# A change to a kernel

A Trainium2 kernel in raw Bass. Each change is traced through the code before it is run; then its result is given, and at the end why.

## The inputs

From the reference program:

~~~python
D_MODEL = 1024
BATCH = 1
SEQ = 256
DEPTH = 2
N_EVEN = (DEPTH + 1) // 2
N_ODD = DEPTH // 2
D_HYENA = D_MODEL // 2
HYENA_ORDER = 2
SHORT_CONV = 3
FILTER_EMB = 33
FILTER_ORDER = 64
DECAY_FAST_PCT = 0.3
DECAY_SLOW_PCT = 1.5
DECAY_TARGET = 1e-2
HEAD_DIM = 64
N_Q_HEADS = (D_MODEL - D_HYENA) // HEAD_DIM
N_KV_HEADS = 2
WINDOW = 128
BLOCK = 128
D_IN0 = (HYENA_ORDER + 1) * D_HYENA + (N_Q_HEADS + 2 * N_KV_HEADS) * HEAD_DIM
RWKV_HEAD = 64
RWKV_HEADS = D_MODEL // RWKV_HEAD
LORA_W = 64
LORA_A = 64
LORA_G = 160
GN_EPS = 64e-5
D_FF = 2816
NORM_EPS = 1e-6
kernel_name = 'hybrid_hyena_swa_rwkv7_macaron_encoder'
~~~

The reference program's inputs, by name, type and shape:

~~~text
x: float32 [1, 256, 1024]
ffn1_norm: float32 [2, 1024]
ffn1_wg: float32 [2, 1024, 2816]
ffn1_wu: float32 [2, 1024, 2816]
ffn1_wd: float32 [2, 2816, 1024]
mix_norm: float32 [2, 1024]
ffn2_norm: float32 [2, 1024]
ffn2_wg: float32 [2, 1024, 2816]
ffn2_wu: float32 [2, 1024, 2816]
ffn2_wd: float32 [2, 2816, 1024]
ab_w_in: float32 [1, 1024, 2304]
ab_conv_w: float32 [1, 3, 1536]
ab_conv_b: float32 [1, 1536]
hy_f1_w: float32 [1, 33, 64]
hy_f1_b: float32 [1, 64]
hy_f2_w: float32 [1, 64, 64]
hy_f2_b: float32 [1, 64]
hy_f3_w: float32 [1, 64, 64]
hy_f3_b: float32 [1, 64]
hy_f4_w: float32 [1, 64, 1024]
hy_sin_freq: float32 [1, 64]
hy_bias: float32 [1, 512]
attn_q_norm: float32 [1, 64]
attn_k_norm: float32 [1, 64]
attn_sink: float32 [1, 8]
ab_w_out: float32 [1, 1024, 1024]
rw_mu: float32 [1, 6, 1024]
rw_w_r: float32 [1, 1024, 1024]
rw_w_k: float32 [1, 1024, 1024]
rw_w_v: float32 [1, 1024, 1024]
rw_w_o: float32 [1, 1024, 1024]
rw_w0: float32 [1, 2, 1024]
rw_w1: float32 [1, 2, 1024, 64]
rw_w2: float32 [1, 2, 64, 1024]
rw_a0: float32 [1, 2, 1024]
rw_a1: float32 [1, 2, 1024, 64]
rw_a2: float32 [1, 2, 64, 1024]
rw_g1: float32 [1, 1024, 160]
rw_g2: float32 [1, 160, 1024]
rw_k_k: float32 [1, 1024]
rw_k_a: float32 [1, 1024]
rw_r_k: float32 [1, 16, 64]
rw_ln_w: float32 [1, 1024]
rw_ln_b: float32 [1, 1024]
~~~

## The kernel

This version passes the check below. Parts that the changes do not touch are left out, as marked.

~~~python
import math
from contextlib import ExitStack
import numpy as np
import concourse.bass as bass
from concourse import mybir
P = 128
C = 1024
L = 256
CT = C // P
F = 2816
FT = F // P
HT = 4
NQ, NKV, HD = 8, 2, 64
LORA_G = 160
CH = 64
NCH = L // CH
NU = 2 * NCH
BLK = CT * P
# ... lines 19 to 23 left out
MIX1_ORDER = "k0 k1 k2 k3 k4 k5 k6 k7 r0 r1 r2 l0 r3 r4 l1 r5 r6 l2 r7 v0 l3 v1 v2 x0 v3 v4 x1 v5 v6 v7".split()
# ... lines 25 to 34 left out
OUT_AT = [(0, 0), (0, 1), (0, 2), (1, 0), (1, 1), (2, 0), (2, 1), (2, 2)]
O_AT = [(0, 2), (1, 0), (1, 1), (1, 2), (2, 0), (2, 1), (3, 0), (3, 1)]
# ... lines 37 to 47 left out
    COL[_n] = _at
    _at += _w
NPAR = _at
# ... lines 51 to 57 stand in the diff
    CC[_n] = _at
    _at += _w
NCONST = _at
# ... lines 61 to 69 left out
def build(nc, io):
    fp32 = mybir.dt.float32
# ... lines 72 to 77 left out
    with ctx:
        def sb(name, shape, dt=fp32):
            return ctx.enter_context(nc.sbuf_tensor(name, shape, dt))
        def sem(name):
            return ctx.enter_context(nc.semaphore(name))
# ... lines 83 to 105 left out
        bank = [gu_bank[:, i // 2, i % 2, :] for i in range(4)]
# ... lines 107 to 110 left out
        DN = bank[4:8]
        def pcol(name, i=0):
            return par[:, COL[name] + i:COL[name] + i + 1]
        def ccols(name, n, off=0):
            return cst[:, CC[name] + off:CC[name] + off + n]
# ... lines 116 to 122 left out
        par_full, feat_full, x_full, ones_full, fw_full, win_full, dft_full, rest_full = (
            sem(f"{n}_full") for n in "par feat x ones fw win dft rest".split())
# ... lines 125 to 141 left out
        def split_hi(act, s, slot=None, uses=None, whole=True):
            slot = s % 2 if slot is None else slot
            cut, _ = parts(s)
            act.wait_ge(raw_full[slot], 16 * (s // 2 + 1) if uses is None else uses)
# ... lines 146 to 152 left out
        def split_lo(dve, s, slot=None):
            slot = s % 2 if slot is None else slot
            cut, _ = parts(s)
# ... lines 156 to 196 left out
        def project(out_ap, slot, b, inp=None, wait=None):
            xh, xl = inp if inp is not None else (HH, HL)
            for k in range(CT):
                if wait is not None:
# ... lines 201 to 214 left out
        def pe_down(pe, slot, b, par_, first, last=False):
            for m in range(CT):
                dst = DN[m // 2][:, (m % 2) * L:(m % 2) * L + L]
# ... lines 218 to 263 left out
        def pe_ffn(pe, n, s0, q0):
# ... lines 265 to 269 left out
            def step(f, o, first=False):
# ... lines 271 to 281 left out
                pe_down(pe, slot, 2, o, first).then_inc(blocks_done, 1)
# ... lines 283 to 334 left out
        def dve_sums(dve, own, n):
            add = lambda a, b, c: nc.vector.tensor_tensor(a, b, c, ALU.add)
# ... lines 337 to 342 left out
            add(std[:, :], XSQ[:, 0, :], XSQ[:, 1, :]).then_inc(sum_ready, 1)
# ... lines 344 to 351 left out
        def act_ffn(act, n, s0, q0):
# ... lines 353 to 356 left out
            def copy(f, o):
# ... lines 358 to 409 left out
        def dve_ffn(dve, n, s0, q0, own):
# ... lines 411 to 415 left out
            both = rstd[:, :].rearrange("p (o t) -> p o t", o=1).broadcast_to([P, 2, L])
            def sums(f, o):
                dve.wait_ge(gx_ready, q0 + f + 1)
                nc.vector.tensor_tensor(gus[o], gu_bank[:, o, :, 0:L], gus[o], ALU.add).then_inc(gsum_ready, 1)
            def rest(f, o):
# ... lines 421 to 423 left out
                nc.vector.tensor_tensor(gus[o], gus[o], both, ALU.mult).then_inc(gs_ready, 1)
# ... lines 425 to 472 left out
        def dve_residual(dve, s, n, j):
            bank_done(dve, s, n, j)
            nc.vector.scalar_tensor_tensor(
                out=X[:, 2 * j:2 * j + 2, :], in0=DN[j][:, :].rearrange("p (a n) -> p a n", a=2), scalar=0.5,
                in1=X[:, 2 * j:2 * j + 2, :], op0=ALU.mult, op1=ALU.add).then_inc(x_ready, 1)
# ... lines 478 to 481 left out
        at = [0]
# ... lines 483 to 502 left out
        at[0] = HC["window"]
# ... lines 504 to 507 left out
        at[0] = NHC + NFW + 4 * 512
# ... lines 509 to 648 left out
        def dve_filter_window(dve, own, n):
# ... lines 650 to 656 left out
            nc.vector.tensor_tensor(HSD[:, 0, :, :], HFB[:, 0, :, :], HFB[:, 1, :, :], ALU.add).then_inc(flt_sum, 1)
# ... lines 658 to 677 left out
        def pe_mix0(pe):
# ... lines 679 to 721 left out
            def k_swapped():
                pe.wait_ge(qn_ready, 5)
                pe.wait_ge(vt_ready, 1)
                nc.tensor.matmul(bank[7][:, 0:L], ccols("perm", P), KN[:, 0, :], start=True, stop=True).then_inc(ks_done, 1)
# ... lines 726 to 795 left out
            def out(k, m):
                b = (0 if k >= HT else 4) + m // 2
                xh, xl = (AH[:, k - HT, :], AL[:, k - HT, :]) if k >= HT else (HH[:, k, :], HL[:, k, :])
                step, at = OUT_AT[b]
# ... lines 800 to 832 left out
        def dve_out(dve, j):
            dve.wait_ge(blocks_done, 3 * S_OUT + 6 + j)
            nc.vector.tensor_tensor(X[:, 2 * j:2 * j + 2, :], OUTB[j][:, :].rearrange("p (a n) -> p a n", a=2),
                                    X[:, 2 * j:2 * j + 2, :], ALU.add).then_inc(x_ready, 1)
# ... lines 837 to 839 left out
        def act_mix0(act):
            A = nc.scalar.activation
# ... lines 842 to 845 left out
            def first(j):
# ... lines 847 to 905 left out
        def dve_mix0(dve, own):
            tt, stt, ts = nc.vector.tensor_tensor, nc.vector.scalar_tensor_tensor, nc.vector.tensor_scalar
# ... lines 908 to 917 left out
            def evacuate(j):
# ... lines 919 to 922 left out
                tt(u_home(j), u_home(j) if j < 3 else ub(j), rstd[:, :], ALU.mult).then_inc(u_ready, 1)
# ... lines 924 to 935 left out
            def norm():
                dve.wait_ge(bc_done, 1)
                for j in range(5):
# ... lines 939 to 941 left out
                    else:
                        own(ts(UQ[:, j, :], UQ[:, j, :], pcol("k_gain"), HD ** -0.5, ALU.mult, ALU.mult))
                        own.settle()
                        tt(KN[:, 0, :], UQ[:, j, :], half(BCAST[j], j), ALU.mult).then_inc(qn_ready, 1)
# ... lines 946 to 966 left out
            def values(t):
                dve.wait_ge(mix_hh, t + 1)
                tt(AL[:, t, :], bank[2][:, 0:L], AH[:, t, :].bitcast(fp32), ALU.subtract).then_inc(mix_hl, 1)
# ... lines 970 to 1007 left out
            for c in range(HT):
# ... lines 1009 to 1016 left out
                tt(y, y, UC[:, c, :], ALU.mult).then_inc(ym_ready, 1)
                dve_mixed(dve, c, HT)
        at[0] = 0
# ... lines 1020 to 1029 left out
        h_at = at[0]
# ... lines 1031 to 1035 left out
        at[0] = h_at
# ... lines 1037 to 1040 left out
        fixed = [[scan2, CT * L, 0], [work[:, :, :, :].rearrange("p i o t -> p (i o t)"), 8 * L, 0],
                 [arena, ARENA, at[0]]]
        odd = [[scan[:, (2 * n + 1) * 3 * BLK:(2 * n + 2) * 3 * BLK], 3 * BLK, 0] for n in range(2)]
        odd.append([raw[:, 1, :], 3 * BLK, 0])
        def splace(n, pools=None):
            for pool in pools or odd + fixed:
                if pool[2] + n <= pool[1]:
                    pool[2] += n
                    return pool[0][:, pool[2] - n:pool[2]]
            raise ValueError((n, [p[1] - p[2] for p in odd + fixed]))
        def per_unit(n=NU, w=CH, pools=None):
# ... lines 1052 to 1074 stand in the diff
        TMPK = splace(L, front)
        RB = TMPK
        etot = [small[:, 40:48], small[:, 48:56]]
        omk = small[:, 24:24 + CT]
        GH, GL = sb("GH", [P, 2, L], f32r), sb("GL", [P, 2, L], f32r)
        blockones, istack = ccols("blockones", P), ccols("istack", CH)
        def mask64(name, off):
            return ccols(name, CH, off).rearrange("p (o s) -> p o s", o=1).broadcast_to([P, NCH, CH])
        def mask(name, z):
            return ccols(name, P, z * P).rearrange("p (o s) -> p o s", o=1).broadcast_to([P, NCH, P])
        def by_unit(a):
            return a.rearrange("p (u t) -> p u t", t=CH)
# ... lines 1087 to 1095 left out
        kk_sq, kk_ss, kk_max, kk_root, kk_rec, kk_bc, kk_ready = (sem(f"kk_{n}") for n in
                                                                "sq ss max root rec bc ready".split())
        ka_ready, c_ready, e_ready = sem("ka_ready"), sem("c_ready"), sem("e_ready")
        tm_ready, rb_ready, bo_done, bo_read = sem("tm_ready"), sem("rb_ready"), sem("bo_done"), sem("bo_read")
        kd_ready, al_ready, be_ready, vc_ready = sem("kd_ready"), sem("al_ready"), sem("be_ready"), sem("vc_ready")
        tr_done, tr_ready, a_done, a_ready = sem("tr_done"), sem("tr_ready"), sem("a_done"), sem("a_ready")
# ... lines 1102 to 1108 stand in the diff
        gn_mean, gn_sq, gn_ss, gn_root, gn_rec, gn_bc, gn_af, gn_c = (sem(f"gn_{n}") for n in
                                                                      "mean sq ss root rec bc af c".split())
        g_done, gt_ready, gn_n = sem("g_done"), sem("gt_ready"), sem("gn_n")
# ... lines 1112 to 1124 left out
        def pe_row_block(pe, slot, b, outs, i, k, wait=None):
            pe.wait_ge(mx_hl, i + 1)
            for m in range(CT):
                if wait is not None and m % 2 == 0:
# ... lines 1129 to 1209 left out
        def heads(dst, cols, w, x, start=True, stop=True):
            for h in range(2):
                r = slice(HD * h, HD * h + HD)
                last = nc.tensor.matmul(dst[r, cols], w[r], x[r], start=start, stop=stop)
# ... lines 1214 to 1229 stand in the diff
        def pe_bonus(pe, t):
            pe.wait_ge(rb_ready, t + 1)
            nc.tensor.matmul(bank[7][:, 0:L], blockones, RB, start=True, stop=True).then_inc(bo_done, 1)
# ... lines 1233 to 1238 left out
        def pe_tr(pe, p, n, cs):
            src = (VC, by_unit(KD[p]), by_unit(BB[p]))[n]
            for c in cs:
                last = heads(bank[7], at64(c), src[:, c], istack)
            return last
        def pe_r_wait(pe, t, i):
# ... lines 1245 to 1247 left out
            else:
                pe.wait_ge(tr_ready, 3 * t + 3)
                pe.wait_ge(t_ready, 12 * t + 12)
                pe.wait_ge(a_ready, 2 * t + 2)
        def pe_r(pe, p, i, z, value):
            u = units(i)[z]
            if value:
                return heads(bank[4], at64(z), BQ[p][:, u, 0:CH], VTK[p][:, u % NCH], start=i == 0)
            return heads(bank[4], at64(z), AR[p][:, u, 0], SCH[i % 2][:, z], stop=False)
        def pe_r_whole(pe, t, p, i):
            pe_r_wait(pe, t, i)
            for z in range(2):
                if i:
                    pe_r(pe, p, i, z, False)
                last = pe_r(pe, p, i, z, True)
            last.then_inc(r_done, 1)
        def pe_u(pe, t, i):
            pe.wait_ge(r_ready, 4 * t + i + 1)
# ... lines 1266 to 1272 stand in the diff
                return
            pe.wait_ge(uu_ready, 4 * t + i + 1)
            if i:
                heads(bank[4], slice(4 * CH, 6 * CH), istack, SCH[i % 2].rearrange("p z v -> p (z v)"), stop=False)
            for z, u in enumerate(units(i)):
                dst, cols = bank[4], at64(4 + z)
                heads(dst, cols, KTK[p][:, u], VTK[p][:, u % NCH], start=i == 0, stop=False)
                last = heads(dst, cols, BTK[p][:, u], UCH[:, z], start=False, stop=i == 0 or z == 1)
            last.then_inc(s_done, 1)
        def pe_y(pe, t, p, i):
            if i == 0:
# ... lines 1284 to 1287 left out
                for c in range(NCH):
                    heads(bank[6], at64(c), VTK[p][:, c], BSUM[:, c], start=c == 0, stop=False)
            pe.wait_ge(uu_ready, 4 * t + i + 1)
            for z, u in enumerate(units(i)):
                c = u % NCH
                if i:
                    heads(bank[6], at64(c), SCH[i % 2][:, z], AR[p][:, u, 1], start=False, stop=False)
                last = heads(bank[6], at64(c), UCH[:, z], AQ[p][:, u], start=False, stop=i == NCH - 1 and z == 1)
            last.then_inc(y_done, 1)
        ZBANK, DBANK, BQBANK = (bank[0], bank[2]), (bank[1], bank[3]), (bank[5], bank[7])
        def pe_tile(pe, t, p, chunks, ahead):
            q = 1 - p
            beta, kappa = by_unit(BB[p]), by_unit(KD[p])
            pe.wait_ge(al_ready, 2 * t + 2)
# ... lines 1302 to 1316 stand in the diff
                pe.wait_ge(va_read, 2)
            else:
                pe.wait_ge(a_ready, 2 * t)
                pe.wait_ge(bo_read, t)
                pe.wait_ge(gt_ready, t) if t > 1 else None
            for z in range(2):
                for c in range(NCH):
# ... lines 1324 to 1331 stand in the diff
            def update(n, z):
                pe.wait_ge(zb_ready, 10 * t + 2 * n + z + 1)
# ... lines 1334 to 1353 stand in the diff
                zee_wait(n, 1)
                if not ahead and n == 0:
# ... lines 1356 to 1365 stand in the diff
                if step and n == 0:
                    pe_r_whole(pe, t - 1, q, 0)
# ... lines 1368 to 1370 left out
                if n == 0:
                    pe_tr_wait(pe, t, 0)
                    pe_tr(pe, p, 0, range(NCH)).then_inc(tr_done, 1)
# ... lines 1374 to 1390 left out
        def act_operands(act, t, part):
            A, cp = nc.scalar.activation, ACT.Copy
# ... lines 1393 to 1399 left out
            elif part == 1:
                if not (isinstance(t, int) and t == 0):
                    act.wait_ge(tr_done, 3 * t - 2)
                A(VC[:, :, :], tile_of(V, t).rearrange("p (c s) -> p c s", c=NCH), cp).then_inc(vc_ready, 1)
# ... lines 1404 to 1411 left out
        def act_etot(act, t, p):
            A = nc.scalar.activation
            ci = CI[:, :].rearrange("p (z c t) -> p z c t", z=2, c=NCH)
            for z in range(2):
                last = A(etot[p][:, z * NCH:(z + 1) * NCH], ci[:, z, :, (CH - 1) if z == 0 else 0], ACT.Exp, scale=-DECAY)
            last.then_inc(e_ready, 1)
        def act_tr(act, t, p, n):
            act.wait_ge(tr_done, 3 * t + n + 1)
            dst = (VTK, KTK, BTK)[n][p]
            src = bank[7][:, 0:(NCH if n == 0 else NU) * CH].rearrange("p (c s) -> p c s", s=CH)
            nc.scalar.activation(dst[:, :, :], src, ACT.Copy).then_inc(tr_ready, 1)
        def act_s(act, t, p, i):
# ... lines 1424 to 1426 left out
            for z, u in enumerate(units(i)):
                nc.scalar.activation(SCH[(i + 1) % 2][:, z, :], bank[4][:, at64(4 + z)], ACT.Copy, scale=etot[p][:, u:u + 1])\
# ... lines 1429 to 1453 stand in the diff
                    act_tr(act, t, p, n)
                if step:
                    act_s(act, t - 1, q, n)
                if ahead and n in (2, 3):
                    act_operands(act, t + 1, n - 1)
                if ahead and n == 3:
# ... lines 1460 to 1477 stand in the diff
        def dve_sums_in_chunk(dve, own, t):
            if not (isinstance(t, int) and t == 0):
                dve.wait_ge(e_ready, 4 * t)
                dve.wait_ge(al_ready, 2 * t)
            for z in range(2):
                own(nc.vector.tensor_tensor_scan(out=(CI if z == 0 else CE)[:, z * L:(z + 1) * L], data0=ccols("reset", L),
                                                 data1=tile_of(LW, t, z), initial=0.0, op0=ALU.mult, op1=ALU.add))
        def dve_sums_past_chunk(dve, own, t):
            tt, z2 = nc.vector.tensor_tensor, slice(L, 2 * L)
            own.settle()
            own(tt(CE[:, 0:L], CI[:, 0:L], tile_of(LW, t, 0), ALU.subtract))
            p1 = CE[:, z2].rearrange("p (c t) -> p c t", c=NCH)
            own(nc.vector.tensor_copy(small[:, 32:36], p1[:, :, CH - 1]))
            own.settle()
            own(tt(p1, small[:, 32:36].rearrange("p (c o) -> p c o", o=1).broadcast_to([P, NCH, CH]), p1, ALU.subtract))
            own.settle()
            tt(CI[:, z2], CE[:, z2], tile_of(LW, t, 1), ALU.add).then_inc(c_ready, 1)
        def dve_kb(dve, own, t, p):
            tt = nc.vector.tensor_tensor
# ... lines 1497 to 1499 left out
            for z in range(2):
                own(tt(BB[p][:, z * L:(z + 1) * L], tile_of(AG, t, z), tile_of(KK, t), ALU.mult))
                ins = tt(KD[p][:, z * L:(z + 1) * L], KAT[:, z * L:(z + 1) * L], tile_of(K, t), ALU.mult)
# ... lines 1503 to 1514 left out
        def dve_alpha(dve, t, p):
            c4 = lambda a: a.rearrange("p (c t) -> p c t", c=NCH)
            dve.wait_ge(e_ready, 4 * t + 1)
            for z in range(2):
                ins = nc.vector.scalar_tensor_tensor(out=AR[p][:, z * NCH:(z + 1) * NCH, 0, :], in0=c4(tile_of(KK, t)),
# ... lines 1520 to 1522 left out
            for z in range(2):
                ins = nc.vector.tensor_tensor(AR[p][:, z * NCH:(z + 1) * NCH, 1, :], c4(tile_of(R, t)),
                                              c4(E2[:, z * L:(z + 1) * L]), ALU.mult)
            ins.then_inc(al_ready, 1)
        def dve_rc(dve, t, i):
            dve.wait_ge(r_done, 4 * t + i + 1)
            nc.vector.tensor_copy(RCH[:, :, :], bank[4][:, 0:P].rearrange("p (z v) -> p z v", z=2)).then_inc(r_ready, 1)
# ... lines 1530 to 1535 left out
            nc.vector.tensor_scalar(tile_of(R, t), bank[6][:, 0:L], 1.0, None, ALU.mult).then_inc(yt_ready, 1)
        def dve_tile(dve, t, p, chunks, ahead, own):
            tt, q = nc.vector.tensor_tensor, 1 - p
# ... lines 1539 to 1561 stand in the diff
            if chunks:
                dve_rc(dve, t - 1, 0)
            for n in range(len(LEVELS)):
                step = chunks and n < NCH
                if step and n:
                    dve_rc(dve, t - 1, n)
                for z in range(2):
                    if z == 0 and step:
# ... lines 1570 to 1584 stand in the diff
                    dve_sums_past_chunk(dve, own, t + 1)
                if not ahead and n == 0:
                    dve_head_rec(dve, 0)
# ... lines 1588 to 1617 left out
        def pool_last(pool):
            pool.wait_ge(qf_ready, 2 * CT)
            pool.wait_ge(t_ready, 12 * CT)
# ... lines 1621 to 1627 left out
        def pool_operands(pool, t, p, part):
# ... lines 1629 to 1633 left out
            else:
                if not (isinstance(t, int) and t == 0):
                    pool.wait_ge(bo_done, t)
                g(TMPK, KD[p][:, 0:L], KD[p][:, L:2 * L], ALU.add).then_inc(tm_ready, 1)
                pool.wait_ge(tm_ready, t + 1)
                g(KD[p], KD[p], E3, ALU.mult).then_inc(be_ready, 1)
        def pool_tile(pool, t, p, ahead):
            for n in range(len(LEVELS)):
                for z in range(2):
                    if n == 0:
# ... lines 1644 to 1651 stand in the diff
            nc.gpsimd.tensor_tensor(BSUM[:, :, :], BQ[p][:, 0:NCH, CH:P], BQ[p][:, NCH:NU, CH:P], ALU.add).then_inc(bs_ready, 1)
            if ahead:
                for part in range(2):
                    pool_operands(pool, t + 1, 1 - p, part)
        def act_mix1(act):
            A, cp = nc.scalar.activation, ACT.Copy
# ... lines 1658 to 1663 left out
            def hi(i):
# ... lines 1665 to 1667 left out
                A(HH[:, i % 4, :], xi[:, i % 4, :], cp).then_inc(mx_hh, 1)
            def hi_triple(j):
# ... lines 1670 to 1672 left out
                A(TH[:, j % 4, :, :], XT[:, j % 4, :, :], cp).then_inc(xt_hh, 1)
# ... lines 1674 to 1677 left out
            def hidden():
                act.wait_ge(blocks_done, past(LSLOT[3]))
                A(HID[:, 0, :], pair_half(LB, 0), ACT.Tanh).then_inc(hid_ready, 1)
                A(HID[:, 1, :], pair_half(LB, 1), cp).then_inc(hid_ready, 1)
                for i in range(2):
                    act.wait_ge(hid_ready, i + 1)
                    A(PH[:, i, :], HID[:, i, :], cp).then_inc(lr_hi, 1)
# ... lines 1685 to 1695 left out
            for n in range(2, RKV_STEPS):
                if n == 4:
                    act.wait_ge(blocks_done, past(SLOT[CT - 1]))
                    for j in range(4):
                        A(K[:, 2 * j * L:(2 * j + 2) * L], KB[j][:, :], cp).then_inc(k_read, 1)
# ... lines 1701 to 1703 left out
                if n == 7:
                    act.wait_ge(blocks_done, past(SLOT[2 * CT - 1]))
                    for j in range(4):
                        A(R[:, 2 * j * L:(2 * j + 2) * L], RB4[j][:, :], cp).then_inc(rp_read, 1)
# ... lines 1708 to 1717 left out
                if n == 8:
# ... lines 1719 to 1722 left out
                    A(GH[:, :, :], GS[:, :, :], cp).then_inc(lr_hi, 1)
# ... lines 1724 to 1733 left out
            A(V[:, 4 * L:6 * L], VB[2][:, :], cp).then_inc(va_read, 1)
            A(V[:, 2 * L:4 * L], VB[1][:, :], cp).then_inc(va_read, 1)
            act.wait_ge(vd_read, 2)
            A(VC[:, :, :], tile_of(V, 0).rearrange("p (c s) -> p c s", c=NCH), cp).then_inc(vc_ready, 1)
# ... lines 1738 to 1748 left out
        def dve_mix1(dve, own):
            V_ = nc.vector
            tt, ts, stt = V_.tensor_tensor, V_.tensor_scalar, V_.scalar_tensor_tensor
# ... lines 1752 to 1770 left out
            def mix(i):
# ... lines 1772 to 1774 left out
                stt(out=xi[:, i % 4, :], in0=XX[:, k, :], scalar=pcol("mu", SINGLES[i // CT] * CT + k), in1=H[:, k, 1:L + 1],
                    op0=ALU.mult, op1=ALU.add).then_inc(xi_ready, 1)
            def lo(i):
                dve.wait_ge(mx_hh, i + 1)
                tt(HL[:, i % 4, :], xi[:, i % 4, :], HH[:, i % 4, :].bitcast(fp32), ALU.subtract).then_inc(mx_hl, 1)
            def mix_triple(j):
                if j >= 4:
                    dve.wait_ge(xt_hl, j - 3)
                for n in range(3):
                    stt(out=XT[:, j % 4, n, :], in0=XX[:, j, :], scalar=pcol("mu", TRIPLES[n] * CT + j), in1=H[:, j, 1:L + 1],
                        op0=ALU.mult, op1=ALU.add).then_inc(xt_ready, 1)
# ... lines 1786 to 1792 left out
            ts(omk, par[:, COL["k_a"]:COL["k_a"] + CT], -1.0, 1.0, ALU.mult, ALU.add).then_inc(omk_ready, 1)
# ... lines 1794 to 1814 left out
            for n in range(2, RKV_STEPS):
# ... lines 1816 to 1820 left out
                if n == 8:
                    for i in range(2):
                        dve.wait_ge(lr_hi, i + 1)
                        tt(PL[:, i, :], HID[:, i, :], PH[:, i, :].bitcast(fp32), ALU.subtract).then_inc(lr_lo, 1)
# ... lines 1825 to 1839 left out
            tt(GL[:, :, :], GS[:, :, :], GH[:, :, :].bitcast(fp32), ALU.subtract).then_inc(lr_lo, 1)
# ... lines 1841 to 1941 left out
        def act_gate(act, t):
            A = nc.scalar.activation
# ... lines 1944 to 1982 left out
        def dve_center(dve, j):
            dve.wait_ge(gn_mean, j + 1)
            nc.vector.scalar_tensor_tensor(out=ytile(j), in0=bank[6][:, 0:L], scalar=-1.0 / HD, in1=ytile(j),
                                           op0=ALU.mult, op1=ALU.add).then_inc(gn_c, 1)
# ... lines 1987 to 1991 left out
        def dve_normal(dve, own, j):
            tt, y = nc.vector.tensor_tensor, ytile(j)
# ... lines 1994 to 2001 left out
            tt(y, y, GT[:, j, :], ALU.mult).then_inc(ym_ready, 1)
# ... lines 2003 to 2006 left out
        def dve_row_low(dve):
            dve.wait_ge(row_hi, 1)
            dve.wait_ge(qf_ready, 2 * CT)
            dve.wait_ge(t_ready, 12 * CT)
# ... lines 2011 to 2027 left out
        def dve_o(dve, j):
            bank_done(dve, S_O + 3, 3, j)
            nc.vector.tensor_tensor(X[:, 2 * j:2 * j + 2, :], OB[j][:, :].rearrange("p (a n) -> p a n", a=2),
                                    X[:, 2 * j:2 * j + 2, :], ALU.add).then_inc(x_ready, 1)
        @block.sync
        def _(sp):
            def fetch(dst, src, full):
                sp.dma_start(dst, src).then_inc(full, 16)
# ... lines 2036 to 2051 left out
            for first, end in ((2, S_O + 1), (S_O + 3, STEPS)):
                if first == S_O + 3:
# ... lines 2054 to 2057 left out
                    sp.wait_ge(xl_ready, 10 * CT)
                    sp.wait_ge(z_done, 10 * CT - 4)
# ... lines 2060 to 2064 left out
                with sp.Fori(0, n) as i:
                    for u in range(2):
                        sp.wait_ge(lo_ready, 2 * i + (first - 1 + u))
                        sp.wait_ge(lo_last, 2 * i + (first - 1 + u))
# ... lines 2069 to 2078 left out
        def _(pe):
# ... lines 2080 to 2088 left out
        def _(act):
# ... lines 2090 to 2108 left out
        def _(pool):
            pool_ffn(pool, S_FFN[0])
            pool_mix0(pool)
            pool_ffn(pool, S_FFN[1])
            pool_ffn(pool, S_FFN[2])
            split_last(pool, S_RKV)
# ... lines 2115 to 2123 stand in the diff
                    split_last(pool, S_O)
            tiles(pool_step)
            pool_last(pool)
            pool_ffn(pool, S_FFN[3])
        @block.vector
        def _(dve):
# ... lines 2130 to 2145 left out
            dve_mix1(dve, own)
            dve_norm_in(dve, 5, ("ffn2_norm", CT), lambda j: dve_o(dve, j))
            dve_ffn(dve, 5, S_FFN[3], 3 * FT, own)
# ... lines 2149 to 2155 stand in the diff
    put("ident", np.eye(P))
    put("istack", np.tile(np.eye(CH), (2, 1)))
    put("blockones", (r[:, None] // HD == r[None, :] // HD) * 1.0)
    put("ones", np.ones((P, P)))
    for j in range(CT):
        put("sel", (np.arange(16)[None, :] == 2 * j + r[:, None] // HD) * 1.0, 16 * j)
        put("selt", (r[:, None] == 2 * j + r[None, :] // HD) * 1.0, P * j)
    put("perm", (r[:, None] == (r[None, :] + HD) % P) * 1.0)
    t, s = np.arange(CH)[:, None], np.arange(CH)[None, :]
    for z in range(2):
        pair = (t // 2 == s // 2) & ((t > s) if z == 0 else (t < s))
# ... lines 2167 to 2177 stand in the diff
    c = np.zeros((P, NHC), np.float32)
    def put(name, a):
        c[:, HC[name]:HC[name] + 2 * a.shape[1]] = a.reshape(2, P, -1).transpose(1, 0, 2).reshape(P, -1)
    t = np.arange(L, dtype=np.float64)
    theta = 2 * np.pi * (t + 0.5) / (2 * L)
    put("cos", np.cos(t[:, None] * theta[None, :]))
    put("sin", np.sin(t[:, None] * theta[None, :]))
    put("icos", np.cos(theta[:, None] * t[None, :]) / L)
    put("isin", np.sin(theta[:, None] * t[None, :]) / L)
    f32 = np.float32
    tt = (t.astype(f32) / f32(L - 1)).astype(f32)
    deltas = np.abs(np.linspace(math.log(1e-2) / 1.5, math.log(1e-2) / 0.3, 512).astype(f32))
    put("window", np.exp((-tt[:, None] * deltas[None, :]).astype(np.float64)))
    d = np.abs(t[:, None] - t[None, :])
    put("dist", np.where(d <= 128, d, 1e30))
# ... lines 2193 to 2195 left out
    feat = np.concatenate([tt[:, None], np.cos(ang), -np.sin(ang)], axis=1)
    c[:FILTER_EMB, HC["feat"]:HC["feat"] + L] = feat.T
    return c
def _blocks(i):
    st = np.zeros((STEPS, P, 3, BLK), np.float32)
    def col(w, m, width=P):
        b = np.zeros((P, CT, P), np.float32)
# ... lines 2203 to 2216 left out
    for b in range(CT):
        step, at = OUT_AT[b]
        st[S_OUT + step, :, at] = halves(i["ab_w_out"][0], 2 * (b % 4), 1 if b < 4 else 0)
    both = lambda w: np.concatenate([w[0], w[1]], axis=-1)
# ... lines 2221 to 2235 left out
    for k in range(CT):
        step, at = O_AT[k]
        st[S_O + step, :, at] = i["rw_w_o"][0][k * P:(k + 1) * P]
    return st.reshape(STEPS, P, 3 * BLK)
def _params(i):
    c = np.zeros((P, NPAR), np.float32)
    def put(name, a, off=0):
        a = a.reshape(-1, P).T
        c[:, COL[name] + off:COL[name] + off + a.shape[1]] = a
# ... lines 2245 to 2271 left out
def kernel(**inputs):
# ... lines 2273 to 2276 left out
    io = [nc.dram_tensor(n, a.shape, mybir.dt.float32, kind="ExternalInput").ap() for n, a in arrays.items()]
    io.append(nc.dram_tensor("out", (P, CT, L), mybir.dt.float32, kind="ExternalOutput").ap())
# ... lines 2279 to 2282 left out
~~~

## The check

Each version is built for the chip and then run in the instruction-level simulator with its race detector on. The run must end, and the outputs must be finite and agree with the reference within bounds. A version can fail by a data race, a semaphore race, a deadlock, NaN or inf, wrong values, a read of memory that it has not written, or a refusal by the build. The simulator fills memory that was never written with NaN and refuses most reads of bytes that still belong to an earlier tile.

## Change 1, to the kernel above

~~~diff
--- before.py
+++ after.py
@@ -51,7 +51,7 @@
 LEVELS = [2, 4, 8, 16, 32]
 ARENA = 18390
 _cn = [("ones", P), ("ident", P), ("istack", CH), ("blockones", P), ("sel", CT * 16), ("selt", CT * P), ("perm", P),
-       ("first", 2 * CH), ("first_incl", 2 * P), ("strict_incl", 2 * P), ("level", len(LEVELS) * 2 * CH), ("reset", L)]
+       ("first", 2 * CH), ("first_incl", 4 * CH), ("strict_incl", 2 * P), ("level", len(LEVELS) * 2 * CH), ("reset", L)]
 CC = {}
 _at = 0
 for _n, _w in _cn:
@@ -1052,23 +1052,24 @@
             return splace(n * w, pools).rearrange("p (u s) -> p u s", s=w)
         def pair(n=NU, w=CH):
             return [per_unit(n, w), per_unit(n, w, fixed)]
+        ZS, TS = 3 * CH, 6 * CH
         CE = splace(2 * L, front)
         AR = [per_unit(NU, 2 * CH, pools).rearrange("p u (i t) -> p u i t", i=2) for pools in (front, fixed)]
         BQ = pair(NU, 2 * CH)
         AQ, KTK, BTK = pair(), pair(), pair()
         VTK = pair(NCH)
-        QF = per_unit(pools=fixed)
+        QF = splace(2 * TS + 2 * CH, fixed)
         BSUM = per_unit(NCH, pools=fixed)
         RCH, UCH, SCH0, SCH1 = (per_unit(2, pools=fixed) for _ in range(4))
         SCH = (SCH0, SCH1)
         BB, KD = ([splace(2 * L, front), splace(2 * L, odd[2:])] for _ in range(2))
-        TQ = splace(2 * NU * CH, odd[1:2]).rearrange("p (z i c s) -> p z i c s", z=2, i=2, c=NCH)
-        ABD = splace(NU * CH, odd[2:]).rearrange("p (z c s) -> p z c s", z=2, c=NCH)
+        T1 = splace(2 * TS + 2 * CH, odd[1:2])
+        T0 = splace(NCH * CH, odd[1:2]).rearrange("p (q c s) -> p q c s", q=2, c=2)
+        ABD = splace(NU * CH + 2 * CH, odd[2:])
         zpools = [[scan3, 4 * L, 0]] + odd + fixed
-        XL = [splace(NU * CH, odd[2:] if n < 3 else odd[1:2]).rearrange("p (z c s) -> p z c s", z=2, c=NCH)
+        XL = [splace(NCH * CH, odd[2:] if n < 3 else odd[1:2]).rearrange("p (q c s) -> p q c s", q=2, c=2)
               for n in range(len(LEVELS))]
-        ZB = [splace(NU * CH, zpools).rearrange("p (z c s) -> p z c s", z=2, c=NCH) for _ in LEVELS[:-1]]
-        ZB.append(splace(NU * CH // 2, zpools).rearrange("p (z c s) -> p z c s", z=2, c=NCH))
+        ZB = splace(NU * CH // 2, zpools).rearrange("p (q z c s) -> p q z c s", q=2, z=2, c=2)
         VC = per_unit(NCH, pools=front)
         E2, E3 = (splace(2 * L, front) for _ in range(2))
         E1, KAT = CE, E2
@@ -1102,7 +1103,7 @@
         aq_done, aq_read, bq_done, abd_ready = sem("aq_done"), sem("aq_read"), sem("bq_done"), sem("abd_ready")
         xl_ready, z_done, zb_ready, d_done, t_ready, t0_ready = (
             sem(n) for n in "xl_ready z_done zb_ready d_done t_ready t0_ready".split())
-        zb_clear, qf_ready = sem("zb_clear"), sem("qf_ready")
+        qf_ready = sem("qf_ready")
         r_done, r_ready, uu_done, uu_ready, y_done, s_done, s_ready = (
             sem(n) for n in "r_done r_ready uu_done uu_ready y_done s_done s_ready".split())
         yt_ready, bs_ready = sem("yt_ready"), sem("bs_ready")
@@ -1214,16 +1215,23 @@
             return last
         def both(p, u):
             return AR[p][:, u].rearrange("p i t -> p (i t)")
-        def side(a, n, h):
+        def t_unit(a, z, c):
+            at = c // 2 * TS + z * ZS + c % 2 * CH
+            return a[:, at:at + CH]
+        def t_chain(a, q):
+            return a[:, q * TS:q * TS + 2 * ZS].rearrange("p (z s) -> p z s", z=2)[:, :, 0:2 * CH]
+        def late_cols(a, n, q, c=None):
+            b, at, w = LEVELS[n], q * TS + (c or 0) * CH, 2 * CH if c is None else CH
+            a = a[:, at + b:at + b + 2 * (ZS - b)].rearrange("p (z x) -> p z x", z=2)[:, :, 0:w]
+            return a.rearrange("p z (k h b) -> p z k h b", h=2, b=b)[:, :, :, 0, :]
+        def early_cols(a, n, at, w, zs):
             b = LEVELS[n]
-            return a.rearrange("p (k h b) -> p k h b", h=2, b=b)[:, :, h, :]
-        def late(z):
-            return 1 - z
-        def side_heads(dst, at, n, w, x):
+            a = a[:, at:at + 2 * (zs + b)].rearrange("p (z x) -> p z x", z=2)[:, :, 0:w]
+            return a.rearrange("p z (k h b) -> p k z h b", h=2, b=b)[:, :, :, 0, :]
+        def both_dirs(dst, n, w, x):
             for h in range(2):
                 r = slice(HD * h, HD * h + HD)
-                out_ = dst[r, at:at + CH // 2].rearrange("p (k b) -> p k b", b=LEVELS[n])
-                last = nc.tensor.matmul(out_, w[r], x[r], start=True, stop=True)
+                last = nc.tensor.matmul(dst[r], w[r], x[r], start=True, stop=True)
             return last
         def at64(n, w=CH):
             return slice(n * w, (n + 1) * w)
@@ -1266,7 +1274,7 @@
             if i == 0:
                 pe.wait_ge(qf_ready, 2 * t + 2)
             for z, u in enumerate(units(i)):
-                last = heads(bank[4], at64(2 + z), QF[:, u], RCH[:, z])
+                last = heads(bank[4], at64(2 + z), t_unit(QF, z, u % NCH), RCH[:, z])
             last.then_inc(uu_done, 1)
         def pe_s(pe, t, p, i):
             if i == NCH - 1:
@@ -1302,15 +1310,15 @@
             pe.wait_ge(be_ready, 2 * t + 1)
             if not (isinstance(t, int) and t == 0):
                 pe.wait_ge(t_ready, 12 * t)
-            for z in range(2):
-                for c in range(NCH):
-                    u = z * NCH + c
-                    last = heads(DBANK[z], at64(c, P), beta[:, u], both(p, u))
+            for q in range(2):
+                for n in range(4):
+                    u = n // 2 * NCH + 2 * q + n % 2
+                    last = heads(DBANK[q], at64(n, P), beta[:, u], both(p, u))
                 last.then_inc(aq_done, 1)
-            for z in range(2):
-                for c in range(NCH):
-                    u = z * NCH + c
-                    last = heads(ZBANK[z], at64(c), AR[p][:, u, 0], beta[:, u])
+            for q in range(2):
+                for n in range(4):
+                    u = n // 2 * NCH + 2 * q + n % 2
+                    last = heads(ZBANK[q], at64(n), AR[p][:, u, 0], beta[:, u])
                 last.then_inc(a_done, 1)
             pe.wait_ge(be_ready, 2 * t + 2)
             if isinstance(t, int) and t == 0:
@@ -1324,8 +1332,10 @@
                     u = z * NCH + c
                     last = heads(BQBANK[z], at64(c, P), kappa[:, u], both(p, u))
                 last.then_inc(bq_done, 1)
-            def zee(n, z, c):
-                return side_heads(ZBANK[z], c * CH // 2, n, XL[n][:, z, c], side(TQ[:, z, 1, c], n, late(z)))
+            def of_chunk(a, n, c):
+                return a.rearrange("p (z c s) -> p c z s", z=2, c=2)[:, c].rearrange("p z (k b) -> p z k b", b=LEVELS[n])
+            def zee(n, j, c):
+                return both_dirs(of_chunk(ZBANK[j][:, 0:P], n, c), n, XL[n][:, j, c], late_cols(T1, n, j, c))
             def zee_wait(n, z):
                 pe.wait_ge(xl_ready, 10 * t + 2 * n + z + 1)
                 pe.wait_ge(t_ready, 12 * t + 2 * n + z + 1)
@@ -1334,20 +1344,20 @@
                 if n == 0:
                     pe.wait_ge(aq_read, 2 * t + z + 1)
                 pe.wait_ge(t0_ready, 10 * t + 2 * n + z + 1)
-                for c in range(NCH):
-                    zb = ZB[n][:, z, c]
-                    zb = side(zb, n, late(z)) if n < len(LEVELS) - 1 else zb.rearrange("p (k b) -> p k b", k=1)
-                    last = side_heads(DBANK[z], P + c * CH // 2, n, TQ[:, z, 0, c], zb)
+                for c in range(2):
+                    zb = ZB[:, z, :, c, :].rearrange("p z (k b) -> p z k b", b=LEVELS[n])
+                    last = both_dirs(of_chunk(DBANK[z][:, P:L], n, c), n, T0[:, z, c], zb)
                 last.then_inc(d_done, 1)
             for n in range(len(LEVELS)):
                 step = chunks and n < NCH
                 if step and n:
                     pe_r_wait(pe, t - 1, n)
                 zee_wait(n, 0)
-                for c in range(NCH):
+                for c in range(2):
                     last = zee(n, 0, c)
                     if step and n:
-                        r = pe_r(pe, q, n, c // 2, c % 2 == 1)
+                        for value in (False, True):
+                            r = pe_r(pe, q, n, c, value)
                 last.then_inc(z_done, 1)
                 if step and n:
                     r.then_inc(r_done, 1)
@@ -1356,10 +1366,10 @@
                     pe_ss(pe, bank[6], range(CT - 2))
                 if n in (1, 2):
                     pe_tr_wait(pe, t, n)
-                for c in range(NCH):
+                for c in range(2):
                     last = zee(n, 1, c)
                     if n in (1, 2):
-                        tr = pe_tr(pe, p, n, (2 * c, 2 * c + 1))
+                        tr = pe_tr(pe, p, n, range(4 * c, 4 * c + 4))
                 last.then_inc(z_done, 1)
                 if n in (1, 2):
                     tr.then_inc(tr_done, 1)
@@ -1429,25 +1439,18 @@
                     .then_inc(s_ready, 1)
         def act_tile(act, t, p, chunks, ahead):
             A, cp, q = nc.scalar.activation, ACT.Copy, 1 - p
-            for z in range(2):
-                act.wait_ge(a_done, 2 * t + z + 1)
-                A(ABD[:, z], z_bank(z), cp).then_inc(abd_ready, 1)
+            for j in range(2):
+                act.wait_ge(a_done, 2 * t + j + 1)
+                A(ABD[:, j * L:(j + 1) * L], ZBANK[j][:, 0:L], cp).then_inc(abd_ready, 1)
             if ahead:
                 act_operands(act, t + 1, 0)
             if chunks:
                 act.wait_ge(e_ready, 4 * t)
             for n in range(len(LEVELS)):
                 step = chunks and n < NCH
-                for z in range(2):
-                    act.wait_ge(z_done, 10 * t + 2 * n + z + 1)
-                    if n == 0 and t == 0 and z == 0:
-                        act.wait_ge(zb_clear, 1)
-                    zb = ZB[n][:, z].rearrange("p c s -> p (c s)")
-                    if n < len(LEVELS) - 1:
-                        zb = side(zb, n, late(z))
-                    else:
-                        zb = zb.rearrange("p (k b) -> p k b", b=LEVELS[n])
-                    A(zb, ZBANK[z][:, 0:P].rearrange("p (k b) -> p k b", b=LEVELS[n]), cp).then_inc(zb_ready, 1)
+                for j in range(2):
+                    act.wait_ge(z_done, 10 * t + 2 * n + j + 1)
+                    A(ZB[:, j].rearrange("p z c s -> p (z c s)"), ZBANK[j][:, 0:P], cp).then_inc(zb_ready, 1)
                 if not ahead and n == 0:
                     act_head_root(act, 0, bank[6])
                 if n < 3:
@@ -1460,18 +1463,15 @@
                     act_etot(act, t + 1, q)
                 if not ahead and n == 3:
                     act_high(act, 0)
-            for z in range(2):
-                act.wait_ge(t_ready, 12 * t + 10 + z - 1)
-                keep = side(TQ[:, z, 1].rearrange("p c s -> p (c s)"), len(LEVELS) - 1, 1 - late(z))
-                A(side(QF[:, z * NCH:(z + 1) * NCH, :].rearrange("p c s -> p (c s)"), len(LEVELS) - 1, 1 - late(z)), keep, cp)\
-                    .then_inc(qf_ready, 1)
+            for j in range(2):
+                act.wait_ge(t_ready, 12 * t + 10 + j - 1)
+                keep = [early_cols(a, len(LEVELS) - 1, j * TS, 2 * CH, ZS) for a in (QF, T1)]
+                A(keep[0], keep[1], cp).then_inc(qf_ready, 1)
             if t:
                 act_gate(act, t)
                 act_square_y(act, t - 1)
             if t == CT - 2:
                 A(small[:, 61:62], eps6[:, 1:2], ACT.Sqrt)
-        def z_bank(z):
-            return ZBANK[z][:, 0:NCH * CH].rearrange("p (c s) -> p c s", s=CH)
         def dve_prefix(dve, own, t):
             dve_sums_in_chunk(dve, own, t)
             dve_sums_past_chunk(dve, own, t)
@@ -1539,23 +1539,31 @@
             eye = istack.rearrange("p (o s) -> p o s", o=1).broadcast_to([P, NCH, CH])
             def units_of(b):
                 return b[:, :].rearrange("p (c s) -> p c s", c=NCH)
-            def turned(z, ready):
+            def dir_mask(at):
+                m = ccols("first_incl", 2 * CH, at).rearrange("p (z o s) -> p z o s", z=2, o=1)
+                return m.broadcast_to([P, 2, 2, CH])
+            def split(a):
+                return a.rearrange("p z (c s) -> p z c s", c=2)
+            def quarter(b, i):
+                return b[:, :].rearrange("p (z c i s) -> p z c i s", z=2, c=2, i=2)[:, :, :, i, :]
+            def turned(n, j, ready):
                 dve.wait_ge(t_ready, ready)
-                nc.vector.transpose(TQ[:, z, 0].rearrange("p c s -> p (c s)"), TQ[:, z, 1].rearrange("p c s -> p (c s)"))\
-                    .then_inc(t0_ready, 1)
-            for z in range(2):
-                dve.wait_ge(aq_done, 2 * t + z + 1)
+                mine = early_cols(T1, n, j * TS, 2 * CH, ZS)
+                nc.vector.transpose(T0[:, j].rearrange("p c s -> p (c s)"), mine).then_inc(t0_ready, 1)
+            for j in range(2):
+                dve.wait_ge(aq_done, 2 * t + j + 1)
                 if t:
-                    dve.wait_ge(qf_ready, 2 * t + z - 1)
-                own(tt(TQ[:, z, 1], units_of(DBANK[z])[:, :, 0:CH], mask64("first_incl", z * P), ALU.mult))
+                    dve.wait_ge(qf_ready, 2 * t + j - 1)
+                own(tt(split(t_chain(T1, j)), quarter(DBANK[j], 0), dir_mask(0), ALU.mult))
             own.settle()
-            for z in range(2):
-                tt(TQ[:, z, 1], TQ[:, z, 1], eye, ALU.add).then_inc(t_ready, 1)
-            for z in range(2):
-                turned(z, 12 * t + z + 1)
-            for z in range(2):
-                tt(AQ[p][:, z * NCH:(z + 1) * NCH, :], units_of(DBANK[z])[:, :, CH:P], mask64("first_incl", z * P + CH),
-                   ALU.mult).then_inc(aq_read, 1)
+            for j in range(2):
+                tt(split(t_chain(T1, j)), split(t_chain(T1, j)), eye.rearrange("p (z c) s -> p z c s", z=2), ALU.add)\
+                    .then_inc(t_ready, 1)
+            for j in range(2):
+                turned(0, j, 12 * t + j + 1)
+            for j in range(2):
+                aq = AQ[p].rearrange("p (z q c) s -> p q z c s", z=2, q=2)[:, j]
+                tt(aq, quarter(DBANK[j], 1), dir_mask(2 * CH), ALU.mult).then_inc(aq_read, 1)
             for z in range(2):
                 dve.wait_ge(bq_done, 2 * t + z + 1)
                 tt(BQ[p][:, z * NCH:(z + 1) * NCH, :], units_of(BQBANK[z]), mask("strict_incl", z), ALU.mult).then_inc(a_ready, 1)
@@ -1570,15 +1578,13 @@
                         dve_uc(dve, t - 1, n)
                     dve.wait_ge(d_done, 10 * t + 2 * n + z + 1)
                     dve.wait_ge(t_ready, 12 * t + 2 * n + z + 1)
-                    b = LEVELS[n]
+                    step_ = DBANK[z][:, P:L].rearrange("p (z k b) -> p z k b", z=2, b=LEVELS[n])
+                    t1 = late_cols(T1, n, z)
                     if n < len(LEVELS) - 1:
-                        t1 = side(TQ[:, z, 1].rearrange("p c s -> p (c s)"), n, late(z))
-                        tt(t1, t1, DBANK[z][:, P:L].rearrange("p (k b) -> p k b", b=b), ALU.add).then_inc(t_ready, 1)
-                        turned(z, 12 * t + 2 * n + z + 3)
+                        tt(t1, t1, step_, ALU.add).then_inc(t_ready, 1)
+                        turned(n + 1, z, 12 * t + 2 * n + z + 3)
                     else:
-                        tt(side(QF[:, z * NCH:(z + 1) * NCH, :].rearrange("p u s -> p (u s)"), n, late(z)),
-                           side(TQ[:, z, 1].rearrange("p c s -> p (c s)"), n, late(z)),
-                           DBANK[z][:, P:L].rearrange("p (k b) -> p k b", b=b), ALU.add).then_inc(t_ready, 1)
+                        tt(late_cols(QF, n, z), t1, step_, ALU.add).then_inc(t_ready, 1)
                 if ahead and n == 0:
                     dve_sums_in_chunk(dve, own, t + 1)
                 if ahead and n == 1:
@@ -1644,8 +1650,10 @@
                         pool.wait_ge(abd_ready, 2 * t + z + 1)
                     elif n == 1:
                         pool.wait_ge(t_ready, 12 * t + 2)
-                    nc.gpsimd.tensor_tensor(XL[n][:, z], ABD[:, z], mask64("level", (z * len(LEVELS) + n) * CH), ALU.mult)\
-                        .then_inc(xl_ready, 1)
+                    mine = early_cols(ABD, n, z * L, 2 * CH, 2 * CH)
+                    turns = lambda a: a.rearrange("p (k z b) -> p k z b", z=2, b=LEVELS[n])
+                    nc.gpsimd.tensor_tensor(turns(XL[n][:, z].rearrange("p c s -> p (c s)")), mine,
+                                            turns(ccols("level", 2 * CH, 2 * n * CH)), ALU.mult).then_inc(xl_ready, 1)
             pool.wait_ge(a_ready, 2 * t + 2)
             if t:
                 pool.wait_ge(y_done, 4 * (t - 1) + 1)
@@ -2115,9 +2123,6 @@
             for part in range(2):
                 pool_operands(pool, 0, 0, part)
             pool.wait_ge(blocks_done, 3 * S_O)
-            for zb in ZB[:-1]:
-                last = nc.gpsimd.memset(zb, 0.0)
-            last.then_inc(zb_clear, 1)
             def pool_step(t, p, c, a):
                 pool_tile(pool, t, p, a)
                 if not c:
@@ -2149,7 +2154,7 @@
             for j in range(4):
                 dve_residual(dve, S_FFN[3] + FT, 4, j)
 def _consts():
-    c = np.zeros((P, NCONST), np.float32)
+    consts = c = np.zeros((P, NCONST), np.float32)
     def put(name, a, off=0):
         c[:, CC[name] + off:CC[name] + off + a.shape[1]] = a
     r = np.arange(P)
@@ -2167,11 +2172,15 @@
         before = (s < t) if z == 0 else (s > t)
         incl = np.tile((before | (s == t)).T * 1.0, (2, 1))
         put("first", np.tile(pair * 1.0, (2, 1)), z * CH)
-        put("first_incl", np.concatenate([np.tile(pair.T * 1.0, (2, 1)), incl], 1), z * P)
+        put("first_incl", np.tile(pair.T * 1.0, (2, 1)), z * CH)
+        put("first_incl", incl, (2 + z) * CH)
         put("strict_incl", np.concatenate([np.tile(before.T * 1.0, (2, 1)), incl], 1), z * P)
         for n, b in enumerate(LEVELS):
             m = (t // (2 * b) == s // (2 * b)) & ((t // b > s // b) if z == 0 else (t // b < s // b))
-            put("level", np.tile(m * 1.0, (2, 1)), (z * len(LEVELS) + n) * CH)
+            side = np.arange(CH) // b % 2 == z
+            cols = np.flatnonzero(side)
+            for copy in range(2):
+                consts[:, CC["level"] + (2 * n + copy) * CH + cols] = np.tile(m * 1.0, (2, 1))[:, cols]
     put("reset", np.tile((np.arange(L) % CH != 0) * 1.0, (P, 1)))
     return c
 def _hconsts():
~~~

### Trace

1. Hunks in order.
- Constants: `first_incl` is `4 * CH` = 256 columns, the same as `2 * P`.
- Placement: `TQ` becomes `T1` (896) and `T0` (256). `QF` goes 512 to 896, `ABD` 512 to 640, `XL` 512 to 256 each. Five `ZB` become one of 256.
- Semaphore `zb_clear` goes, with its Pool memset and its ACT wait.
- Helpers: `t_unit`, `t_chain`, `late_cols`, `early_cols`, `both_dirs` replace `side` and `side_heads`.
- `pe_u` reads `t_unit(QF, ...)`.
- `pe_tile`: operand products are grouped by chunk pair with `for q in range(2)`; `zee` and `update` cover both directions in 2 chunks; `pe_r` and `pe_tr` are re-interleaved.
- `act_tile`: copies go per pair j, and the `QF` early columns are copied.
- `dve_tile`: masks, transposes and updates go per pair.
- Pool: `XL` is built from `early_cols(ABD, ...)` with a packed level mask.
- `_consts`: `first_incl` and `level` are laid out anew.

2. Index helpers. `t_unit`: z=0,c=0 at 0; z=1,c=1 at 256; z=0,c=2 at 384; z=1,c=3 at 640. `late_cols` for b=2, q=0: z=0 starts at 2, z=1 at 2+190=192, taking every other block, so odd blocks of direction 0 and even blocks of direction 1. For b=32, q=1, c=1 the slice ends at 448+32+320=800, inside 896. `early_cols` on T1, b=32, q=1 ends at 384+448=832, inside 896. On `ABD`, 256+320=576, inside 640. The gap columns are sliced away by `[:, :, 0:w]` and the h=0 choice. Bounds hold.

3. Does merging both directions into one stationary operand mix values? XL has even block columns from z=0 (rows t odd) and odd ones from z=1 (rows t even). For direction 0, late columns are odd, and the unwanted product is XL(z=1)[t even, s odd] times T1(z=0)[t even, col odd]. T1 at that level is block diagonal with blocks of b, so that factor is 0. Direction 1 mirrors it. Unwanted rows are exact zeros. The interleaved T0 is also block diagonal with blocks of at most 32, so the 32x32 block transpose gives its true transpose.

4. PSUM layouts. `of_chunk` writes position z*64 + c*32 + k*b. ACT copies 128 columns to `ZB[:, j]` as (z c s), and `update` reads `ZB[:, z, :, c, :]`. DVE reads `(z k b)` with k = 64/b, matching `late_cols` of width 128. `quarter` reads n = z*2+c, as the PE loop writes `n // 2 * NCH + 2 * q + n % 2`. Masks sit at z*CH and (2+z)*CH, as `dir_mask(0)` and `dir_mask(2 * CH)` expect.

5. Is the single `ZB` overwritten while PE reads it? ACT at level n+1 waits `z_done`. `zee(n+1, j)` waits `t_ready` 12t+2(n+1)+j+1, which DVE raises only after `d_done` for (n, j). Ordered. Without `zb_clear`, does ACT write `scan3` too soon? `zee_wait` needs `xl_ready`, which Pool raises after `blocks_done, 3 * S_O`. That ordering survives, and no element of the compact `ZB` is read unwritten.

6. `QF` coverage: DVE writes the late columns, ACT the early ones after `t_ready` 12t+9+j, which is the level-3 update of pair j. ACT reaches them after `z_done` of level 4, behind the earlier `pe_u` in PE program order. Closed.

7. Transpose: `mine` is [P, k, z, b] and the output is [P, 128]; the element counts agree. The Trainium skill does not say whether the builder wants equal shapes. Open, a small chance of refusal. Space: the odd slots shrink; `fixed` grows 384 words, and its start is in left-out lines.

8. Names inside `pe_tile`. It opens with `q = 1 - p`, the parity of the tile whose chunks are run. The new loops `for q in range(2):` stand directly in the same function body, twice. Is `q` restored? Printed lines from there to the level loop define `of_chunk`, `zee`, `zee_wait` and `update`; none assigns `q`. After the second loop `q` is 1. ACT and DVE use `j` and keep their own `q = 1 - p`; PE does not.

9. Trips. Tile t=0, p=0: 1-p is 1, and no chunks of an earlier tile run. Tile t=1, p=1: the right value is 0, yet `pe_r_whole(pe, t - 1, q, 0)` runs with 1. It reads `BQ[1][:, 0, 0:CH]`, another unit of `BQ[1]`, and `VTK[1]`. These belong to tile 1, not tile 0. Tile t=2, p=0: `q` is 1, right by chance. Every odd tile goes wrong, including the later `pe_r(pe, q, n, c, value)`.

10. Is the read of `BQ[1]` ordered with its writer? DVE in tile 1 writes `BQ[p]` after `bq_done`, raising `a_ready` to 3 and 4. PE waits in `pe_r_wait` for tile 0: `a_ready` 2, `t_ready` 12, `tr_ready` 3. Its `zee_wait(0, 1)` adds `t_ready` 14 and `xl_ready` 12. DVE raises `t_ready` 14 with the eye additions, before the transposes, the AQ reads and the BQ writes. Neither orders the BQ write before the PE read. In the other direction, DVE writes BQ before it waits on `r_done` in `dve_rc(dve, t - 1, 0)`. So write and read are unordered. The PE wait on `aq_read` is in `update`, and even that precedes the BQ write in DVE order.

11. `VTK[1]` at that moment: tile 1's first `pe_tr` is issued after `pe_r_whole`, so ACT has not filled it. By the visible placement order it lies in reused memory, probably finite old contents. Even without the race, tile 0's recurrence would use the wrong operands and the values would be wrong.

12. Remaining places. `pe_r` order over c and value equals the old c//2, c%2 order. `pe_tr` ranges 0..3 and 4..7 cover eight units. The SP waits `xl_ready` 10*CT and `z_done` 10*CT-4 still fit XL[0..2] in the raw slot.

13. Weighing. The direction packing is sound. The shadowed `q` in `pe_tile` makes odd tiles use the wrong parity. With the race detector on, the unordered PE read of `BQ[1]` against the DVE write in tile 1 is expected to be met first. Wrong values rank second, and a build refusal over the transpose or the space is a small chance. The forecast is a data race.

Verdict before the run: it fails with a data race (chance of passing: 4 in 100).

### Result

The version read memory that it had not written, or went out of bounds.

~~~text
RuntimeError: Attempt to read data for sbuf tensor scan2_51 (id: 21) accessed memory that's potentially conflicting with
  - HX (line 80, 
~~~

## Trying a fix

Steps 8 to 10 found it: `q` stays 1 in `pe_tile`, so tile 1 reads `BQ[1]` before its write. By the printed placement `BQ[1]` likely lies in `scan2`, the tensor the message names. `HX` is the conflicting tensor; the message is cut there. Both loops need another name.

~~~diff
--- before.py
+++ after.py
@@ -1311,13 +1311,13 @@
             if not (isinstance(t, int) and t == 0):
                 pe.wait_ge(t_ready, 12 * t)
-            for q in range(2):
+            for j in range(2):
                 for n in range(4):
-                    u = n // 2 * NCH + 2 * q + n % 2
-                    last = heads(DBANK[q], at64(n, P), beta[:, u], both(p, u))
+                    u = n // 2 * NCH + 2 * j + n % 2
+                    last = heads(DBANK[j], at64(n, P), beta[:, u], both(p, u))
                 last.then_inc(aq_done, 1)
-            for q in range(2):
+            for j in range(2):
                 for n in range(4):
-                    u = n // 2 * NCH + 2 * q + n % 2
-                    last = heads(ZBANK[q], at64(n), AR[p][:, u, 0], beta[:, u])
+                    u = n // 2 * NCH + 2 * j + n % 2
+                    last = heads(ZBANK[j], at64(n), AR[p][:, u, 0], beta[:, u])
                 last.then_inc(a_done, 1)
             pe.wait_ge(be_ready, 2 * t + 2)
~~~

With `j` as the loop name, `q` keeps `1 - p`, so tile 1 reads `BQ[0]` and `VTK[0]`, which the waits in `pe_r_wait` cover. No address, count or bank of the direction packing moves. The remaining risk is a second fault hidden behind the first, in the placements of left-out lines or in the packed levels; the printed waits and layouts recount cleanly, so a pass is likely. Chance of passing: 88 in 100.

The patched version passed the check.

The pass confirms that the two loops' name `q` was the fault, and that placement and the repacked levels hold with `q` kept as `1 - p`; the patched version was not run on a chip. It cures the fault and gives up neither an overlap nor any part of the change. Placing `BQ[1]` in `scan2` rests on the printed `fixed` list, behind `AR[1]`. No printed line needs the same repair.

## Why change 1 failed

The deciding rule is the stated check's: a version fails by a read of memory that it has not written, and the simulator refuses most reads of bytes that still belong to an earlier tile. Before the change no loop in the printed part of `pe_tile` rebound the parity, so the waits in `pe_r_wait` covered the operands read. A chip would be harmed too (not run): during each odd tile the code feeds the preceding even tile's pending recurrence from the wrong buffers, whether or not those bytes are filled.

The trace in hindsight. Steps 8 and 9 reached the real cause. The forecast failed in steps 10, 11 and 13. Step 10 treated the early read of `BQ[1]` only as an unordered pair with DVE's write. It did not ask what the bytes hold when the read comes first. Tile 1 is the first tile with p=1, so no earlier tile had filled `BQ[1]`, and `pair` places the second buffer in the `fixed` pools, which begin with storage that has other uses. Under the stated check, a read that runs before that first write fails the version.

Step 11 saw an early read for `VTK[1]`, calling the contents "probably finite old contents", but did not ask the same of `BQ[1]`, whose bytes still belonged to `HX`. The race in step 10 may be real as well, but no run shows it reported. Step 7 left the transpose's shapes and the space open; the patched version keeps both as the change wrote them, and it builds and passes.

To carry over. When a loop is rewritten inside a long function, check that its variable does not overwrite a name used further down. If it selects the wrong half of a double buffer, find that half's first write and its memory's former owner before choosing between a race and an unwritten read.
